# A change to a kernel

A Trainium2 kernel in raw Bass. Each change is traced through the code before it is run; then its result is given, and at the end why.

## The inputs

From the reference program:

~~~python
D_MODEL = 2048
BATCH = 1
SEQ = 256
DEPTH = 1
CHUNK = 64
N_MIXERS = 4
CONV_KERNEL = 31
LN_EPS = 1e-5
RWKV_HEAD_DIM = 64
RWKV_HEADS = D_MODEL // RWKV_HEAD_DIM
DECAY_LORA = 96
AAA_LORA = 96
GATE_LORA = 256
GN_EPS = 64e-5
SHORT_KERNEL = 3
FOX_HEAD_DIM = 128
FOX_HEADS = D_MODEL // FOX_HEAD_DIM
Q_BLOCK = 128
D_FF = 4 * D_MODEL
RMS_EPS = 1e-6
D_MIX = D_MODEL
D_POOL = D_MIX // 2
POOL_WINDOWS = (2, 4, 8, 16)
N_POOL_GROUPS = len(POOL_WINDOWS)
POOL_GROUP = D_POOL // N_POOL_GROUPS
D_ATTN = D_MIX - D_POOL
N_HEADS = 8
HEAD_DIM = D_ATTN // N_HEADS
IDX_HEADS = 16
IDX_DIM = 64
INDEXER_SCALE = (IDX_HEADS * IDX_DIM) ** -0.5
MAX_TOPK = 256
N_BUCKETS = 32
MAX_DISTANCE = 128
PEER_HEADS = 8
PEER_KEYS = 128
N_EXPERTS = PEER_KEYS * PEER_KEYS
PEER_QDIM = 256
PEER_HALF = PEER_QDIM // 2
PEER_TOPK = 16
PEER_CHUNK = 128
ALPHA = (2 * DEPTH) ** 0.25
BETA = (8 * DEPTH) ** -0.25
NEG_INF = -1e30
D_IN = sum(SPLIT_SIZES)
_drawn_inputs = setup_inputs
def setup_inputs(seed=0):
    out = dict(first_inputs(seed))
    for name, value in second_inputs(seed + 1).items():
        if name != "x":
            out[name + "_2"] = value
    return out
def setup_inputs(seed=0):
    import zlib
    import numpy as np
    out = dict(_drawn_inputs(seed))
    spreads = {}
    factors = {'norm1_g': 3.041,
     'cc_b_in': 3.117,
     'cc_ln_g': 2.944,
     'cc_ln_b': 3.298,
     'ln2_b_2': 2.79,
     'norm2_g': 3.358,
     'cc_dw_b': 3.354,
     'cc_b_out': 3.996}
    for name, (base, spread) in spreads.items():
        noise = np.random.default_rng([zlib.crc32(name.encode()), seed]).standard_normal(out[name].shape)
        drawn = base * np.exp(spread * noise) if base else spread * noise
        out[name] = __import__('jax').numpy.asarray(drawn.astype(out[name].dtype))
    for name, factor in factors.items():
        out[name] = (out[name] * factor).astype(out[name].dtype)
    return out
~~~

## The kernel

This version passes the check below. Parts that the changes do not touch are left out, as marked.

~~~python
from contextlib import ExitStack
import concourse.bass as bass
from concourse import mybir
F32 = mybir.dt.float32
F32R = mybir.dt.float32r
U32 = mybir.dt.uint32
ACT = mybir.ActivationFunctionType
ALU = mybir.AluOpType
AX = mybir.AxisListType.X
P = 128
TOK = 256
NT = TOK // P
D = 2048
KT = D // P
D_FF = 4 * D
# ... lines 16 to 31 left out
PEER_HEADS = 8
PEER_TOPK = 16
KEYS = 128
SLOTS = PEER_HEADS * PEER_TOPK
RING = 8
# ... lines 37 to 40 left out
REST = D - DENSE
V_SLOTS = 5
V_ROWS = 6
G_IN, G_OUT, G_MLP, G_PROJ, G_MIX, G_QRY, G_END = 0, 8, 12, 44, 54, 58, 62
SUBS = 8
PARTS = 4
PART = TOK // 2 // PARTS
HALF = SLOTS // 2
SHARE = HALF // PARTS
PART_ROWS = ("s0 s1 s2 s3 r0 r1 r2 r3 " * 2
             + "s0 s1 s2 s3 x1 x2 r2 r3 " * 2
# ... lines 52 to 57 stand in the diff
C_ID, C_ONE, C_IOTA, C_CAUSAL, C_CNT, C_HOT, C_ALPHA, C_END = 0, 128, 256, 384, 896, 1920, 2304, 2432
V_N1, V_N2, V_FIN, V_BV, V_BG, V_DWB, V_LNG, V_LNB, V_BOUT, V_L1G, V_L1B, V_PSC, V_END = (
    0, 16, 32, 48, 64, 80, 96, 112, 128, 144, 160, 176, 184)
PROJ_ORDER = (8, 9, 0, 1, 4, 5, 2, 3, 6, 7)
CHOSEN = ((0, 0, 0), (1, 0, 0), (0, 0, 1), (1, 0, 1), (0, 1), (0, 2), (0, 3), (1, 1), (1, 2), (1, 3))
SCORED = ((0, 0, 0), (1, 0, 0), (0, 0, 1), (1, 0, 1), (0, 1), (1, 1), (0, 2), (1, 2), (0, 3), (1, 3))
def build(nc, a, out):
    with ExitStack() as ctx:
        def sem(name):
            return ctx.enter_context(nc.semaphore(name))
        def at(name, offset, shape, dtype=F32):
            return nc.alloc_sbuf_tensor_at(name, [shape[0], *shape[1:]], dtype, offset=offset)
        KB = 1024
        base = (nc.sbuf_base + 63) // 64 * 64
        o_x, o_t, o_ah, o_al = base, base + 16 * KB, base + 32 * KB, base + 48 * KB
# ... lines 73 to 75 left out
        X = at("X", o_x, [P, KT, TOK])
        T = at("T", o_t, [P, KT, TOK])
        fold = T[:, KT - 4:KT]
        A = at("A", o_ah, [P, 2, KT, TOK], F32R)
        assert o_al == o_ah + KT * TOK * 4
# ... lines 81 to 86 left out
        VT = at("VT", o, [P, V_END]); o += V_END * 4
        dwT = at("dwT", o, [P, KT, 32]); o += KT * 32 * 4
# ... lines 89 to 94 left out
        ident = cst[:, C_ID:C_ID + P]
        ones = cst[:, C_ONE:C_ONE + P]
        alpha_id = cst[:, C_ALPHA:C_ALPHA + P]
        xnat = at("xnat", o_z + 16 * KB, [P, NT, D])
        xsc = at("xsc", o_z + 32 * KB, [P, NT, D])
# ... lines 100 to 158 left out
        eid = at("eid", o, [P, NT, SLOTS], U32); o += KB
        o_gate = o
        gate = at("gate", o, [P, NT, SLOTS]); o += KB
        dots = at("dots", o, [P, NT, SLOTS]); o += KB
# ... lines 163 to 166 left out
        ering = at("ering", o, [P, 2, RING], U32); o += 64
# ... lines 168 to 172 left out
        pick = at("pick", o, [P, PARTS, P]); o += 2 * KB
# ... lines 174 to 188 left out
        def row(t, j):
            if j < RING // 2:
                return rows_split[:, j, :]
            return (rows_raw if t else rows_act)[:, j - RING // 2, :]
# ... lines 193 to 217 left out
        bank = [psum(f"bank{m}") for m in range(4)]
        misc = [psum(f"misc{m}") for m in range(4)]
# ... lines 220 to 229 left out
        consts_in, cst2_in, rows_in = sems("consts_in", "cst2_in", "rows_in")
# ... lines 231 to 234 left out
        rbB_ok, brow_ps, brow_ok, brow_out = sems("rbB_ok", "brow_ps", "brow_ok", "brow_out")
# ... lines 236 to 250 left out
        subk_in, subT_ps, subT_ok, hn_ps, hn_ok = sems("subk_in", "subT_ps", "subT_ok", "hn_ps", "hn_ok")
        key_ps, key_ok, gcen_ok, gexp_ok, eid_ok = sems(
            "key_ps", "key_ok", "gcen_ok", "gexp_ok", "eid_ok")
        row_in = sems(*[f"row_in{j}" for j in range(RING)])
        row_used, ering_ok, gelu_ok, coef_ok = sems("row_used", "ering_ok", "gelu_ok", "coef_ok")
        keyT_ps, keyT_ok, coefT_ps, coefT_ok, oh_ok, quad_ps, mat_ok = sems(
            "keyT_ps", "keyT_ok", "coefT_ps", "coefT_ok", "oh_ok", "quad_ps", "mat_ok")
        key_neg_ok = sem("key_neg_ok")
        zsum_ok = sem("zsum_ok")
        half_ok, half_ps = n_hi["ln1"], n_op["ln1"]
        vhi_ok, vlo_ok, ghi_ok, glo_ok, piece_used, vring_ok = sems(
            "vhi_ok", "vlo_ok", "ghi_ok", "glo_ok", "piece_used", "vring_ok")
        v_in = part_in + [subk_in]
# ... lines 264 to 269 stand in the diff
            def __call__(self, instruction, hold=True):
                instruction.then_inc(self.semaphore, 1)
                self.count += 1
                if hold:
                    self.engine.wait_ge(self.semaphore, self.count)
        w_conv = a["cc_w_in"][0].rearrange("(k p) (h g n) -> g p k h n", p=P, h=2, n=256)
        w_co = a["cc_w_out"][0].rearrange("(k p) (g n) -> g p k n", p=P, n=512)
        w_1 = a["mlp_w1"][0].rearrange("(k p) (q g n) -> q g p k n", p=P, q=4, n=512)
        w_2 = a["mlp_w2"][0].rearrange("(q k p) (g n) -> q g p k n", p=P, q=4, n=512)
# ... lines 279 to 288 left out
        def _(sp):
            def conv_chunk(c, g):
                for half in range(2):
                    sp.dma_start(raw[:, c, :, 256 * half:256 * half + 256],
                                 w_conv[bass.ds(g, 1), :, 4 * c:4 * c + 4, half, :]
                                 .rearrange("o p k n -> (o p) k n")).then_inc(raw_in[c], 16)
            def chunk(c, view, g, G):
                sp.wait_ge(lo_done, G * SUBS + (2 * c + 2 - SUBS))
                sp.dma_start(raw[:, c, :, :], view[bass.ds(g, 1), :, 4 * c:4 * c + 4, :]
                             .rearrange("o p k n -> (o p) k n")).then_inc(raw_in[c], 16)
            sp.dma_start(cst[:, 0:C_CAUSAL], a["table"][:, 0:C_CAUSAL]).then_inc(BT_in, 16)
            for c in range(4):
                cols = slice(c * D // 4, (c + 1) * D // 4)
# ... lines 302 to 305 left out
            sp.dma_start(cst[:, C_CAUSAL:C_END], a["table"][:, C_CAUSAL:C_END]).then_inc(cst2_in, 16)
# ... lines 307 to 344 left out
            def load_gains():
                sp.wait_ge(glo_ok, KEYS // 2)
                for i, name in enumerate(("ln2_g", "ln2_b")):
                    sp.dma_start(gb[i][:], a[name].broadcast_to([P, D])).then_inc(gb_in, 16)
            sp.wait_ge(row_used, RING + TOK // 2 + HALF + 3 * SHARE)
            value_rows(0, 0)
            sp.wait_ge(row_used, RING + NT * SLOTS)
# ... lines 352 to 358 left out
            for t in range(NT):
                for half in range(2):
                    cols = slice(half * D // 2, (half + 1) * D // 2)
# ... lines 362 to 365 left out
        def _(pool):
# ... lines 367 to 372 left out
            def centred_and_summed():
                pool.wait_ge(n_meansb["lnc"], 1)
                for first, end in ((0, 4), (4, 8), (8, 12), (12, 14)):
                    if first == 12:
                        pool.wait_ge(conv_step, 7 * CONV_STEPS)
                    nc.gpsimd.tensor_tensor(Z[:, first:end, :], Z[:, first:end, :],
                                            mean_sb[:].unsqueeze(1).broadcast_to([P, end - first, TOK]), ALU.add
                                            ).then_inc(n_cent["lnc"], 1)
                for n, (first, end, other) in enumerate(((0, 4, 4), (0, 4, 8), (0, 2, 2), (0, 1, 1))):
# ... lines 382 to 388 left out
            def gather(table, t, first, n):
                with pool.Fori(0, n // (2 * RING)) as r:
                    for half in range(2):
                        nc.gpsimd.tensor_copy(ering[:, half, :],
                                              eid[:, t, bass.ds((2 * r + half) * RING + first % SLOTS, RING)]
                                              ).then_inc(ering_ok, 1)
                        pool.wait_ge(ering_ok, 2 * r + (half + 1 + first // RING))
                        for j in range(RING):
                            pool.wait_ge(row_used, (2 * r + half) * RING + (first + j + 1))
                            pool.sem_inc(passed, 1)
# ... lines 399 to 404 stand in the diff
                    pool.wait_ge(eid_ok, CHOSEN.index((t, 0, h)) + 1)
# ... lines 406 to 412 stand in the diff
                half = N // RING % 2
                if n % RING == 0:
                    nc.gpsimd.tensor_copy(ering[:, half, :], part_eid[:, n:n + RING]).then_inc(ering_ok, 1)
                    pool.wait_ge(ering_ok, N // RING + 1)
                if name == "x3":
                    pool.wait_ge(alpha_ps, 1)
                    pool.wait_ge(rest_ok, 1)
                if name == "x4":
                    pool.wait_ge(alpha_ps, 2)
                before = [m for m in range(n) if PART_ROWS[m] == name]
                pool.wait_ge(row_used, RING + max([N - RING] + [SLOTS + HALF + m for m in before]) + 1)
                pool.indirect_dma_start(part_row[name], None, a["peer_u"][0],
                                        bass.IndirectOffsetOnAxis(ering[:, half, n % RING:n % RING + 1], 0)
                                        ).then_inc(row_in[n % RING], 16)
            def value_rows(N, half, first, n):
                for j in range(first, first + n):
                    pool.sem_inc(passed, 1)
                    pool.wait_ge(row_used, N * RING + (j + 1))
                    pool.sem_inc(passed, 1)
                    pool.indirect_dma_start(vrow[j], None, a["peer_v"][0],
                                            bass.IndirectOffsetOnAxis(ering[:, half, j:j + 1], 0),
                                            element_offset=DENSE).then_inc(row_in[j], 16)
            def value_experts(Q, half, t):
                nc.gpsimd.tensor_copy(ering[:, half, :], eid[:, t, bass.ds((Q - t * (SLOTS // RING)) * RING, RING)]
                                      ).then_inc(vring_ok, 1)
                pool.wait_ge(vring_ok, Q + 1)
            V_FIRST = NT * SLOTS // RING
            pool.wait_ge(row_used, RING + NT * SLOTS)
            value_experts(0, 0, 0)
            value_rows(V_FIRST, 0, 0, V_ROWS)
            pool.wait_ge(mat_ok, 2 + 2 * SLOTS // 4)
            value_rows(V_FIRST, 0, V_ROWS, RING - V_ROWS)
            value_experts(1, 1, 0)
            value_rows(V_FIRST + 1, 1, 0, RING)
            pairs = SLOTS // RING // 2
            for t in range(NT):
                with pool.Fori(1 if t == 0 else pairs, pairs * (t + 1)) as r:
                    for half in range(2):
                        value_experts(2 * r + half, half, t)
                        value_rows(2 * r + (half + V_FIRST), half, 0, RING)
        @block.tensor
        def _(pe):
# ... lines 455 to 485 left out
            def mean_of_sum(ready, value, done):
                pe.wait_ge(ready, value)
                nc.tensor.matmul(misc[0][:, 0:TOK], ones, tile_sum[:], start=True, stop=True).then_inc(done, 1)
            for m in range(4):
                pe.sem_inc(bank_free[m], 1)
            def turn_vectors():
                pe.wait_ge(consts_in, 16 * 11)
# ... lines 493 to 495 left out
            def turn_taps():
                pe.wait_ge(rows_in, 32)
                pe.wait_ge(n_out["rms1"], KT)
# ... lines 499 to 524 left out
            def bias_rows(first, end):
                def work():
                    pe.wait_ge(n_out["rms1"], KT)
                    pe.wait_ge(cst2_in, 16)
# ... lines 529 to 600 left out
            def tail_columns():
                pe.wait_ge(wt_in, 64)
                pe.wait_ge(n_out["rms3"], 2 * KT)
# ... lines 604 to 718 left out
            def tokens_turned(first):
                for r in range(first, first + 4):
                    if r >= 4:
                        pe.wait_ge(key_ok, SCORED.index((r % 2, 2 + (r - 4) // 2)) + 1)
# ... lines 723 to 736 left out
            def second_head():
                pe.wait_ge(bank_free[3], G_QRY + 2)
                pe.wait_ge(hn_ok, 4)
                for t in range(NT):
                    score(misc[2 + t], t, 2, 2)
            def key_scores(g):
                def work():
                    pe.wait_ge(bank_free[3], G_QRY + g + 2)
                    pe.wait_ge(hn_ok, 4)
                    if g != 2:
                        pe.wait_ge(key_ok, SCORED.index((1, g - 2) if g == 3 else (1, 0, 1)) + 1)
# ... lines 748 to 750 left out
            def first_queries(*tiles):
                for m in tiles:
                    pe.wait_ge(bank_free[m], G_QRY + 1)
                for k in range(KT):
                    pe.wait_ge(n_out["ln1"], 2 * (k // 2) + 2)
                    pe.wait_ge(raw_in[k // 4], (G_QRY + 9) * 16)
                    for m in tiles:
# ... lines 758 to 761 left out
                        if k == KT - 1:
                            last.then_inc(bank_done[m], 1)
            def queries(g, hooks):
                for s in range(SUBS):
# ... lines 766 to 769 left out
                    elif s == 0:
                        pe.wait_ge(wq_t_in, 16 + 16 * (g // 2 + 1))
                    elif s == 4:
                        pe.wait_ge(wq_z_in, 64 + 32 * (g // 2 + 1))
                    for m in range(4):
                        if s == 0:
                            pe.wait_ge(bank_free[m], G_QRY + g + 1)
                        for k in range(2):
                            kt = 2 * s + k
                            last = nc.tensor.matmul(bank[m][:, 0:TOK],
                                                    query_weight(g, kt)[:, m * P:(m + 1) * P],
                                                    X[:, kt, :], start=(kt == 0), stop=(kt == KT - 1))
# ... lines 782 to 787 left out
            pe.wait_ge(key_ok, SCORED.index((1, 0, 0)) + 1)
# ... lines 789 to 794 left out
            key_scores(3)()
            tokens_turned(4)
            pe.sem_inc(quad_ps, 2)
            pe.sem_inc(piece_used, 2 * PIECES)
            def turn_keys(t):
                pe.wait_ge(eid_ok, CHOSEN.index((t, 3)) + 1)
                for k in range(2):
                    last = nc.tensor.transpose(misc[t][:, k * P:(k + 1) * P], eijs[:, t, k, :], ident)
                last.then_inc(keyT_ps, 1)
# ... lines 804 to 809 stand in the diff
                    last = nc.tensor.matmul(acc[t][c][:, 0:CUTS[c + 1] - CUTS[c]], alpha_id,
                                            hnat[:, t, CUTS[c]:CUTS[c + 1]], start=True, stop=False)
                last.then_inc(alpha_ps, 1)
            def part_tokens(q):
                for c in range(4):
                    pe.wait_ge(hn_ok, 9 + max(4 * q + c - 1, 0))
                    nc.tensor.matmul((bank[2], misc[1])[c % 2][:], pick[:, q, :], hnat[:, 1, 512 * c:512 * c + 512],
                                     start=True, stop=True).then_inc(hn_ps, 1)
            def to_parts(src, at_col, n):
                pe.wait_ge(half_ok, n)
                for q in range(PARTS):
                    last = nc.tensor.matmul(bank[3][:, at_col + q * HALF:at_col + (q + 1) * HALF], pick[:, q, :], src,
                                            start=True, stop=True)
                last.then_inc(half_ps, 1)
            def part_weights(q):
                pe.wait_ge(coef_ok, 3 + q)
                pe.wait_ge(mat_ok, 2 + min(TOK // 2 // 4 + q * PART // 4, EARLY_STEPS + 1))
                nc.tensor.matmul(misc[2][:, 0:PART], coef[:, 1, :], ident[:, q * PART:(q + 1) * PART], start=True, stop=False)
                nc.tensor.matmul(misc[2][:, 0:PART], part_coef[:], stack[:], start=False, stop=True).then_inc(coefT_ps, 1)
            def quads(first, rounds):
                with pe.Fori(first, first + rounds) as r:
                    for h in range(2):
                        q = 2 * r + h
                        if 2 * first < EARLY_STEPS:
                            pe.wait_ge(oh_ok, 13 * q + 13)
                        else:
                            pe.wait_ge(oh_ok, 5 * q + (8 * EARLY_STEPS + 5))
                        pe.wait_ge(mat_ok, q + 1)
                        for i in range(4):
# ... lines 839 to 849 stand in the diff
            quads(0, 8)
            to_parts(eid_half[:], 0, 1)
            quads(8, 8)
            to_parts(gate[:, 1, HALF:SLOTS], 256, 2)
            pe.wait_ge(hn_ok, 13)
            turn_keys(1)
            pe.wait_ge(keyT_ok, 1)
            part_tokens(1)
            for q in range(2):
                part_weights(q)
                part_tokens(2 + q)
                if q:
                    pe.wait_ge(half_ok, 3)
                    pe.wait_ge(hn_ok, 9 + 4 * PARTS)
# ... lines 864 to 866 left out
            pe.wait_ge(coefT_ok, PARTS)
            quads(24, 1)
            part_weights(3)
            pe.wait_ge(coefT_ok, 1 + PARTS)
            quads(25, 7)
            pe.wait_ge(mat_ok, 2 + 2 * SLOTS // 4)
            nc.tensor.transpose(misc[3][:, 0:P], coefT[:, 1, :], ident).then_inc(coefT_ps, 1)
            def products(i, c, t, stop=False):
                cols = slice(CUTS[c], CUTS[c + 1])
# ... lines 876 to 881 left out
            for i in range(KEYS):
                pe.wait_ge(glo_ok, i + 1)
                pe.wait_ge(vlo_ok, i + 1)
                if i < KEYS - 1:
# ... lines 886 to 889 left out
                    continue
# ... lines 891 to 894 left out
        def _(act):
            def round_sub(G, s, raw_count):
# ... lines 897 to 904 left out
                nc.scalar.copy(w_hi[:, s % 4], raw[:, s // 2, 2 * (s % 2):2 * (s % 2) + 2, :]).then_inc(hi_done, 1)
# ... lines 906 to 927 left out
            def rms_tiles(n, g, base):
                for m in range(4):
                    k = 4 * g + m
                    act.wait_ge(n_out[n], k + 1)
                    nc.scalar.copy(A_hi[:, k, :], T[:, k, :]).then_inc(n_hi[n], 1)
                    if base + k >= 4:
                        act.wait_ge(ssq_ok, base + k - 3)
                    nc.scalar.activation(xsq[:, m, :], X[:, k, :], ACT.Square).then_inc(n_sq[n], 1)
# ... lines 936 to 942 left out
            act.dma_start(rb[:], a["rel_bias"]).then_inc(rows_in, 16)
            act.dma_start(dwn[0:4 * TAPS, :], a["cc_dw"][0].rearrange("j (c n) -> (j c) n", c=4)).then_inc(rows_in, 16)
# ... lines 945 to 948 left out
            for c in range(4):
                act.wait_ge(part_in[c], 16)
                nc.scalar.activation(T[:, 2 * c:2 * c + 2, :], xnat[:, 0, 512 * c:512 * c + 512].rearrange("p (k n) -> p k n", k=2),
                                     ACT.Square, accum_out=xstat[:, 0, c:c + 1]).then_inc(xsq_ok, 1)
            act.wait_ge(warm_xeps_ok, 2)
            nc.scalar.activation(xstat[:, :, 6], xstat[:, :, 5], ACT.Sqrt).then_inc(xsq_ok, 1)
            for r in range(8):
                if r == 3:
                    act.wait_ge(vt_ps, 1)
                    nc.scalar.copy(VT[:], bank[0][:, 0:V_END]).then_inc(vt_ok, 1)
                act.wait_ge(x_ps, r + 1)
                nc.scalar.copy(X[:, 2 * r:2 * r + 2, :], x_banks[r][:].rearrange("p (k t) -> p k t", k=2)).then_inc(x_ok, 1)
            for s in range(2):
                round_sub(0, s, 32)
            for r in range(8):
# ... lines 964 to 966 left out
                nc.scalar.copy(A_hi[:, 2 * r:2 * r + 2, :], T[:, 2 * r:2 * r + 2, :]).then_inc(n_hi["rms1"], 1)
            def tap_diagonals(g, taps):
                for i in range(2):
                    for j in taps:
                        nc.scalar.activation(diag[:, i, j, :], ident, ACT.Copy,
                                             scale=dwT[:, bass.ds(2 * g + i, 1), j:j + 1].rearrange("p o j -> p (o j)")
                                             ).then_inc(diag_ok, 1)
            def sigmoids(g):
                for i in range(2):
                    act.wait_ge(bank_done[i], g + 1)
                    act.wait_ge(bank_free[2 + i], g + 1)
                    act.sem_inc(passed, 1)
                    nc.scalar.activation(sig[:, i, :], bank[i][:, 0:TOK], ACT.Sigmoid,
                                         bias=VT[:, bass.ds(V_BG + i + 2 * g, 1)]).then_inc(bank_free[i], 1)
            def gates(g):
                sigmoids(g)
                if not (isinstance(g, int) and g == 0):
                    act.wait_ge(taps_ps, 2 * g)
                    act.sem_inc(passed, 1)
# ... lines 986 to 990 left out
            def bias_rows_out(first, end):
                for h in range(first, end):
                    act.wait_ge(brow_ps, h + 1)
                    nc.scalar.copy(brow[:, h, :], misc[h % 3][:, 0:384]).then_inc(brow_ok, 1)
# ... lines 995 to 1004 left out
            act.dma_start(scratch.rearrange("(h p x) -> p h x", p=P, x=384), brow[:]).then_inc(brow_out, 16)
# ... lines 1006 to 1030 left out
            for c, (first, end) in enumerate(CHUNKS):
                act.wait_ge(n_out["lnc"], c + 1)
                for k in range(first, end):
                    nc.scalar.activation(T[:, k, :], Z[:, k, :], ACT.Silu, bias=VT[:, V_LNB + k:V_LNB + k + 1],
                                         scale=VT[:, V_LNG + k:V_LNG + k + 1]).then_inc(silu_ok, 1)
                act.wait_ge(silu_ok, end)
                nc.scalar.copy(B_hi[:, first:end, :], T[:, first:end, :]).then_inc(n_hi["lnc"], 1)
# ... lines 1038 to 1048 left out
            def fold_banks(G):
                for m in range(4):
                    act.wait_ge(bank_done[m], G + 1)
                    act.sem_inc(passed, 1)
                    nc.scalar.copy(fold[:, m, :], bank[m][:, TOK:2 * TOK]).then_inc(fold_ok, 1)
# ... lines 1054 to 1083 left out
            def small_weights():
                take_root("rms3")
                act.wait_ge(n_op["rms3"], KT)
                act.wait_ge(n_mean["rms3"], 1)
                act.wait_ge(brow_out, 16)
# ... lines 1089 to 1100 left out
            def tail():
                act.wait_ge(tail_ps, 1)
                nc.scalar.copy(kw[:], misc[0][0:IDX_DIM + IDX_HEADS, 0:TOK]).then_inc(tail_ok, 1)
                round_sub(G_PROJ + 2, 3, landed(G_PROJ + 2))
                act.wait_ge(tail_ps, 2)
                act.wait_ge(n_op["rms3"], KT)
                nc.scalar.copy(kidx[:], misc[2][:, 0:TOK]).then_inc(tail_ok, 1)
# ... lines 1108 to 1122 left out
            def values(i):
                for kb in range(NT):
                    act.wait_ge(v_ps, 2 * i + kb + 1)
                    nc.scalar.copy(vnat[:, kb, 512 * i:512 * i + 512], misc[2 + kb][:]).then_inc(v_ok, 1)
# ... lines 1127 to 1144 left out
            for p in range(2):
                act.wait_ge(pm_ok, 4 * p + 4)
                nc.scalar.copy(A_hi[:, 4 * p:4 * p + 4, :], proj[:, 4 * p:4 * p + 4, :]).then_inc(pm_hi, 1)
# ... lines 1148 to 1168 left out
            def query_out(g, m):
                act.wait_ge(bank_done[m], G_QRY + g + 1)
                nc.scalar.copy(qh[:, 4 * (g % 2) + m, :], bank[m][:, 0:TOK]).then_inc(bank_free[m], 1)
# ... lines 1172 to 1174 left out
            def head_scores(h):
                for t in range(NT):
                    act.wait_ge(key_ps, SCORED.index((t, 0, h)) + 1)
                    scores(misc[2 * h + t], t, 2 * h, 2)
            def group_scores(g):
                for t in range(NT):
                    act.wait_ge(key_ps, SCORED.index((t, g)) + 1)
                    scores(misc[2 * (g % 2) + t], t, 4 * g, 4)
            def tokens_out(first):
                for r in range(first, first + 4):
                    act.wait_ge(hn_ps, r + 1)
                    nc.scalar.copy(hnat[:, r // 4, 512 * (r % 4):512 * (r % 4) + 512], misc[r % 4][:]).then_inc(hn_ok, 1)
# ... lines 1187 to 1189 left out
            nc.scalar.copy(subT[:], misc[3][:, 0:2 * P].rearrange("p (i k) -> p i k", i=2)).then_inc(subT_ok, 1)
# ... lines 1191 to 1202 left out
            def hot_quad(t, r, h):
                q, first = 2 * r + (h + 32 * t), 8 * r + 4 * h
                act.wait_ge(quad_ps, q + 1)
                act.sem_inc(passed, 1)
                for k in range(2):
                    for i in range(4):
                        nc.scalar.activation(hot[:, h, k, i, :], cst[:, C_IOTA:C_IOTA + KEYS], ACT.Abs,
                                             bias=neg_key[:, k, bass.ds(first + i, 1)]).then_inc(oh_ok, 1)
                act.wait_ge(oh_ok, 13 * q + 8)
                act.sem_inc(passed, 1)
# ... lines 1213 to 1215 left out
                act.sem_inc(passed, 1)
                for i in range(4):
                    nc.scalar.activation(hot[:, h, 0, i, :], hot[:, h, 0, i, :], ACT.Copy,
                                         scale=coefT[:, t, bass.ds(first + i, 1)]).then_inc(oh_ok, 1)
            def weights_out(t, q, r, h):
                act.wait_ge(quad_ps, 2 * r + (h + 8 * q + 32 * t + 3))
                act.sem_inc(passed, 1)
                nc.scalar.copy(wmat[:, t * PARTS + q, :, bass.ds(8 * r + 4 * h, 4)].rearrange("p i n -> p n i"),
# ... lines 1224 to 1232 left out
            def weigh(t, first, end):
                act.wait_ge(row_used, RING + SLOTS * t + end)
                nc.scalar.activation(gelu[:, t, first:end], dots[:, t, first:end], ACT.Gelu).then_inc(gelu_ok, 1)
            def part_gelu(q):
                weigh(1, HALF + q * SHARE, HALF + (q + 1) * SHARE)
            def part_coefT(q):
                act.wait_ge(coefT_ps, 2 + q)
                nc.scalar.copy(coefT[:, 1, q * PART:(q + 1) * PART], misc[2][:, 0:PART]).then_inc(coefT_ok, 1)
            def part_tokens_out(q):
                for c in range(4):
                    act.wait_ge(hn_ps, 8 + 4 * q + c + 1)
                    nc.scalar.copy(hpart[q % 2][:, 512 * c:512 * c + 512], (bank[2], misc[1])[c % 2][:]).then_inc(hn_ok, 1)
            def keys_out(t):
                act.wait_ge(keyT_ps, t + 1)
                nc.scalar.mul(neg_key[:], misc[t][:, 0:2 * P].rearrange("p (s n) -> p s n", s=2), -1.0).then_inc(key_neg_ok, 1)
                if t:
                    nc.scalar.copy(keyT[:], misc[t][:, 0:2 * P].rearrange("p (s n) -> p s n", s=2)).then_inc(keyT_ok, 1)
                act.wait_ge(key_neg_ok, t + 1)
            def soft(t):
                act.wait_ge(gcen_ok, t + 1)
                nc.scalar.activation(gate[:, t, :], gate[:, t, :], ACT.Exp).then_inc(gexp_ok, 1)
            def value_high(i, cols):
                if cols.start == 0:
                    act.wait_ge(v_in[i % V_SLOTS], 16 * (i // V_SLOTS) + 32)
                    act.wait_ge(piece_used, PIECES * i + 2)
                nc.scalar.copy(v_hi[i % 2][:, cols], v_raw[:, i % V_SLOTS, cols]).then_inc(vhi_ok, 1)
# ... lines 1259 to 1270 stand in the diff
            act.sem_inc(mat_ok, 2)
            act.wait_ge(coefT_ok, 1)
            for h in range(2):
                hot_quad(0, 0, h)
            for q in range(3):
                part_quads(0, q, True)
            soft(1)
            load_table(ACT.Gelu, 4)
            part_quads(0, 3, False)
            keys_out(1)
            weigh(1, 0, HALF)
            act.wait_ge(eid_ok, len(CHOSEN))
            part_tokens_out(1)
            for q in range(2):
                part_gelu(q)
                part_coefT(q)
                part_tokens_out(2 + q)
# ... lines 1288 to 1292 left out
            early, late = slice(0, EARLY), slice(EARLY, DENSE)
            act.wait_ge(row_used, RING + last_use("x2") + 1)
# ... lines 1295 to 1305 left out
            act.wait_ge(mat_ok, 2 + 2 * SLOTS // 4)
# ... lines 1307 to 1311 left out
            act.wait_ge(coefT_ps, 2 + PARTS)
            nc.scalar.copy(coef[:, 1, :], misc[3][:, 0:P]).then_inc(coefT_ok, 1)
# ... lines 1314 to 1322 left out
        def _(dve):
# ... lines 1324 to 1348 left out
            def reciprocal_root(n, ps, eps, done):
                dve.wait_ge(done, 1)
# ... lines 1351 to 1374 left out
            dve.sem_inc(rsq_ok, 4)
            dve.sem_inc(row_used, RING)
# ... lines 1377 to 1386 left out
            V.tensor_scalar(xstat[:, :, 5], xstat[:, :, 4], 1.0 / D, RMS_EPS, ALU.mult, ALU.add).then_inc(warm_xeps_ok, 1)
            dve.wait_ge(xsq_ok, 4 * NT + 1)
            step(V.reciprocal(xstat[:, :, 7], xstat[:, :, 6]))
            for half in range(2):
                cols = slice(half * D // 2, (half + 1) * D // 2)
                for t in range(NT):
                    V.tensor_scalar(xsc[:, t, cols], xnat[:, t, cols], xstat[:, t, 7:8], None, ALU.mult).then_inc(xsc_ok, 1)
# ... lines 1394 to 1398 left out
            for r in range(8):
                dve.wait_ge(x_ps, r + 9)
                for i in range(2):
                    k = 2 * r + i
                    V.tensor_scalar(T[:, k, :], misc[r % 4][:, i * TOK:(i + 1) * TOK], VT[:, V_N1 + k:V_N1 + k + 1],
                                    None, ALU.mult).then_inc(n_out["rms1"], 1)
# ... lines 1405 to 1407 left out
            dve.wait_ge(rows_in, 32)
            V.tensor_copy(rbB[:], rb[:].unsqueeze(2).broadcast_to([BUCKETS, HEADS, P])).then_inc(rbB_ok, 1)
# ... lines 1410 to 1415 left out
            def convolve(g, first, steps, mean_out=False):
# ... lines 1417 to 1422 left out
                for n in range(steps):
# ... lines 1424 to 1436 left out
                    elif j < TAPS:
                        V.scalar_tensor_tensor(z if j == TAPS - 1 else partial, upad[:, i, j:j + TOK], tap(g, i, j),
                                               partial, ALU.mult, ALU.add).then_inc(conv_step, 1)
# ... lines 1440 to 1449 left out
            dve.sem_inc(conv_step, 2)
            convolve(7, LAST_TAPS, LAST_STEPS)
            def conv_scaled(c):
                first, end = CHUNKS[c]
                V.tensor_tensor(Z[:, first:end, :], Z[:, first:end, :], over_tiles(rstd[:], end - first),
                                ALU.mult).then_inc(n_out["lnc"], 1)
            dve.wait_ge(brow_out, 16)
# ... lines 1457 to 1467 left out
            def folded(q, G, g, late):
                for m in range(4):
                    dve.wait_ge(fold_ok, q * 32 + (16 * late + 4 * g + m + 1))
                    V.tensor_tensor(sq[:, m, :], bank[m][:, 0:TOK], fold[:, m, :], ALU.add).then_inc(bank_free[m], 1)
            def mlp_in(q):
                for g in range(4):
                    G = q * 8 + (G_MLP + g)
                    folded(q, G, g, 0)
                    for m in range(4):
                        dve.wait_ge(relu_ok, q * 16 + (4 * g + m + 1))
                        V.tensor_tensor(sq[:, m, :], relu[:, m, :], relu[:, m, :], ALU.mult).then_inc(rsq_ok, 1)
# ... lines 1479 to 1505 left out
            def read_out(i):
# ... lines 1507 to 1513 left out
                dve.sem_inc(proj_ok, 4)
            def accumulate(b, heads, fill, before=0):
                nk = P * (b + 1)
                per = 512 // nk
                for i, h in enumerate(heads):
# ... lines 1519 to 1522 left out
                    V.scalar_tensor_tensor(score[:, 0:nk], misc[n % 4][:, (i % per) * nk:(i % per + 1) * nk],
                                           widx[:, b, h:h + 1], score[:, 0:nk] if before + i else causal(b),
                                           ALU.mult, ALU.add).then_inc(idx_acc, 1)
# ... lines 1526 to 1540 left out
            for k in range(KT):
                V.scalar_tensor_tensor(X[:, k, :], X[:, k, :], VT[:, V_FIN + k:V_FIN + k + 1], misc[3][:, 0:TOK],
                                       ALU.mult, ALU.mult).then_inc(n_out["rms3"], 1)
# ... lines 1544 to 1546 left out
            V.tensor_scalar(widx[:], misc[1][:, 0:TOK].rearrange("p (t n) -> p t n", t=NT)[:, :, IDX_DIM:IDX_DIM + IDX_HEADS],
                            IDX_SCALE, None, ALU.mult).then_inc(tail_ok, 1)
            dve.wait_ge(tail_ok, 3)
            dve.wait_ge(cst2_in, 16)
# ... lines 1551 to 1580 left out
            def softmax_in(b, fills):
                nk, l = P * (b + 1), L[b][:]
                per = 512 // nk
                for h in range(HEADS):
                    dve.wait_ge(lg_ps, fills + h // per + 1)
                    V.scalar_tensor_tensor(L[b][:, h, :], misc[h // per][:, (h % per) * nk:(h % per + 1) * nk],
                                           P ** -0.5, BT[:, h, TOK - nk:TOK], ALU.mult, ALU.add).then_inc(lg_ok, 1)
# ... lines 1588 to 1610 left out
            for n, (b, i) in enumerate(((1, 0), (0, 0), (1, 1), (0, 1))):
# ... lines 1612 to 1615 left out
                if n % 2:
                    dve.wait_ge(att_lo, n + 1)
                    dve.sem_inc(mix_op, 2)
            running, minus_mean = misc[3][:, 0:TOK], misc[0][:, TOK:2 * TOK]
            step(V.memset(running, 0.0))
            for g in range(3):
                for m in range(4):
# ... lines 1623 to 1625 left out
                    V.tensor_tensor(xk, bank[m][:, 0:TOK], xk, ALU.add).then_inc(bank_free[m], 1)
# ... lines 1627 to 1650 left out
            for m in range(4):
# ... lines 1652 to 1654 left out
                V.tensor_tensor(xk, bank[m][:, 0:TOK], xk, ALU.add).then_inc(bank_free[m], 1)
            def mix_scaled(c):
                first, end = CHUNKS[c]
                step(V.tensor_tensor(X[:, first:end, :], X[:, first:end, :], over_tiles(rstd[:], end - first), ALU.mult))
                for k in range(first, end):
                    V.tensor_scalar(X[:, k, :], X[:, k, :], VT[:, V_L1G + k:V_L1G + k + 1],
                                    VT[:, V_L1B + k:V_L1B + k + 1], ALU.mult, ALU.add).then_inc(n_out["ln1"], 1)
# ... lines 1662 to 1672 left out
            def choose(t, g, *head):
                dve.wait_ge(key_ok, SCORED.index((t, g, *head)) + 1)
# ... lines 1675 to 1681 left out
                step(V.tensor_tensor(cand[:, 0:n, :].rearrange("p h (i j) -> p h i j", i=16),
                                     v[:, :, 0, :].unsqueeze(3).broadcast_to(four),
                                     v[:, :, 1, :].unsqueeze(2).broadcast_to(four), ALU.add))
# ... lines 1685 to 1689 left out
                step(V.tensor_tensor(onehot[:, :, 0:16 * n, :], bijf[:, :, 0:16 * n].unsqueeze(3).broadcast_to([P, 2, 16 * n, 16]),
                                     cst[:, C_IOTA:C_IOTA + 16].unsqueeze(1).unsqueeze(1).broadcast_to([P, 2, 16 * n, 16]),
                                     ALU.is_equal))
                pf = posf[:, 0:2 * n, :].rearrange("p (h s) i -> p h s i", s=2)
                for s in range(2):
                    oh = onehot[:, s, 0:16 * n].rearrange("p (h k) i -> p h k i", h=n)
                    step(V.tensor_tensor(oh, oh, pf[:, :, s, :].unsqueeze(2).broadcast_to(four), ALU.mult), hold=s)
                mine = slice(16 * first, 16 * (first + n))
                step(V.tensor_reduce(eijs[:, t, :, mine], onehot[:, :, 0:16 * n, :], AX, ALU.add))
                step(V.scalar_tensor_tensor(eidf[:, 0:16 * n], eijs[:, t, 0, mine], float(KEYS), eijs[:, t, 1, mine],
                                            ALU.mult, ALU.add))
                V.tensor_copy(eid[:, t, mine], eidf[:, 0:16 * n]).then_inc(eid_ok, 1)
                b3 = best[:, 0:16 * n].rearrange("p (h k) -> p h k", k=16)
                step(V.tensor_tensor(gate[:, t, mine].rearrange("p (h k) -> p h k", k=16), b3,
                                     b3[:, :, 0:1].broadcast_to([P, n, 16]), ALU.subtract))
            def gates(t):
                g3 = gate[:, t, :].rearrange("p (h k) -> p h k", k=16)
                dve.wait_ge(gexp_ok, t + 1)
                step(V.tensor_reduce(gsum[:, t, :], g3, AX, ALU.add))
# ... lines 1709 to 1718 stand in the diff
                                               accum_out=dots[:, t, r * RING + j:r * RING + j + 1]
                                               ).then_inc(row_used, 1)
            iota = cst[:, C_IOTA:C_IOTA + KEYS]
            def part_dots(q, first, n):
                dve.wait_ge(hn_ok, 9 + 4 * (q + 1))
                for i in range(q * SHARE + first, q * SHARE + first + n):
                    N = SLOTS + HALF + i
                    dve.wait_ge(row_in[i % RING], 16 * (N // RING) + 16)
                    V.tensor_tensor_reduce(out=part_row[PART_ROWS[i]], in0=part_row[PART_ROWS[i]], in1=hpart[q % 2][:],
                                           scale=1.0, scalar=0.0, op0=ALU.mult, op1=ALU.add,
                                           accum_out=dots[:, 1, HALF + i:HALF + i + 1]).then_inc(row_used, 1)
            def membership():
                step(V.tensor_reduce(member[:], ident.rearrange("p (b n) -> p b n", b=PARTS), AX, ALU.add), hold=False)
                step(V.tensor_reduce(stack[:], ident.rearrange("p (b n) -> p n b", b=PARTS), AX, ALU.add), hold=False)
                step(V.memset(coef[:, 1, HALF:SLOTS], 0.0), hold=False)
                step(V.memset(part_coef[:], 0.0))
                V.tensor_scalar(rest[:], hnat[:, :, DENSE:D], ALPHA, None, ALU.mult).then_inc(rest_ok, 1)
            def experts_to_parts():
                step(V.scalar_tensor_tensor(eid_half[:], eijs[:, 1, 0, HALF:SLOTS], float(KEYS), eijs[:, 1, 1, HALF:SLOTS],
                                            ALU.mult, ALU.add))
                dve.sem_inc(half_ok, 1)
            def of_members(col):
                return V.tensor_tensor(part_gate[:], bank[3][:, col:col + 256].rearrange("p (q b s) -> p q b s", q=PARTS, b=PARTS),
                                       member[:].unsqueeze(1).unsqueeze(3).broadcast_to([P, PARTS, PARTS, SHARE]), ALU.mult)
            def experts_in_parts():
                dve.wait_ge(half_ps, 1)
                step(of_members(0))
                step(V.tensor_reduce(eid_half[:].rearrange("p (q s) -> p q s", q=PARTS),
                                     part_gate[:].rearrange("p q b s -> p q s b"), AX, ALU.add))
                V.tensor_copy(part_eid[:], eid_half[:]).then_inc(eid_ok, 1)
            def gates_in_parts():
                dve.wait_ge(half_ps, 2)
                step(of_members(256))
                dve.sem_inc(half_ok, 1)
            def one_hots(r):
                for h in range(2):
                    q = 2 * r + (h + 32)
                    dve.wait_ge(quad_ps, q + 1)
                    V.tensor_tensor(hot[:, h, 1], iota.unsqueeze(1).broadcast_to([P, 4, KEYS]),
                                    keyT[:, 1, bass.ds(8 * r + 4 * h, 4)].unsqueeze(2)
                                    .broadcast_to([P, 4, KEYS]), ALU.is_equal).then_inc(oh_ok, 1)
                    for i in range(4):
                        V.tensor_scalar(hot[:, h, 0, i, :], iota,
                                        keyT[:, 0, bass.ds(8 * r + (4 * h + i), 1)],
                                        coefT[:, 1, bass.ds(8 * r + (4 * h + i), 1)],
                                        ALU.is_equal, ALU.mult).then_inc(oh_ok, 1)
            def coefficients(t, n):
                dve.wait_ge(gelu_ok, t + 1)
                V.tensor_tensor(coef[:, t, 0:n], gelu[:, t, 0:n], gate[:, t, 0:n], ALU.mult).then_inc(coef_ok, 1)
            def part_coefficients(q):
# ... lines 1769 to 1771 left out
                V.tensor_tensor(part_coef[:, HALF:SLOTS].rearrange("p (b s) -> p b s", b=PARTS), part_gate[:, q],
                                gelu[:, 1, mine].unsqueeze(1).broadcast_to([P, PARTS, SHARE]), ALU.mult).then_inc(coef_ok, 1)
# ... lines 1774 to 1782 left out
            def gathered(n):
                j, N, t = n % RING, NT * rounds + n // RING, n // SLOTS
                dve.wait_ge(row_in[j], 16 * N + 16)
                dve.wait_ge(row_used, N * RING + (RING + j))
                V.scalar_tensor_tensor(rest[:, t, :], vrow[j], coef[:, t, n % SLOTS:n % SLOTS + 1],
                                       rest[:, t, :], ALU.mult, ALU.add).then_inc(row_used, 1)
# ... lines 1789 to 1791 left out
            dve.wait_ge(hn_ok, 4)
# ... lines 1793 to 1800 left out
            dve.sem_inc(gcen_ok, 1)
# ... lines 1802 to 1805 left out
            dve.wait_ge(hn_ok, 8)
# ... lines 1807 to 1812 left out
            dve.sem_inc(gcen_ok, 1)
# ... lines 1814 to 1819 left out
            dve.sem_inc(half_ok, 1)
# ... lines 1821 to 1834 left out
            dve.wait_ge(coefT_ok, PARTS)
# ... lines 1836 to 1840 left out
            dve.wait_ge(coefT_ok, 1 + PARTS)
# ... lines 1842 to 1844 left out
            dve.wait_ge(coef_ok, 2 + PARTS)
            for i in range(KEYS):
                if i == KEYS // NT:
                    dve.wait_ge(coefT_ok, 2 + PARTS)
# ... lines 1849 to 1864 left out
            def norm_out(t, half):
# ... lines 1866 to 1875 left out
                V.scalar_tensor_tensor(y[:, t, cols], y[:, t, cols], f[:, 4:5], gb[1][:, cols],
                                       ALU.mult, ALU.add).then_inc(y_ok, 1)
            dve.wait_ge(row_used, (NT + 2) * (SLOTS // RING) * RING + RING)
# ... lines 1879 to 1909 left out
def kernel(**inputs):
# ... lines 1911 to 1922 left out
    args["table"] = nc.dram_tensor("in_table", table.shape, F32, kind="ExternalInput").ap()
# ... lines 1924 to 1927 left out
~~~

## The check

Each version is built for the chip and then run in the instruction-level simulator with its race detector on. The run must end, and the outputs must be finite and agree with the reference within bounds. A version can fail by a data race, a semaphore race, a deadlock, NaN or inf, wrong values, a read of memory that it has not written, or a refusal by the build. The simulator fills memory that was never written with NaN and refuses most reads of bytes that still belong to an earlier tile.

## Change 1, to the kernel above

~~~diff
--- before.py
+++ after.py
@@ -52,6 +52,8 @@
              + "s0 s1 s2 s3 x1 x2 x3 s0 s1 s2 s3 x1 x2 x3 x4 s0 "
              + "s1 s2 s3 x1 x2 x3 x4 s0 s1 s2 s3 x1 x3 x4 s0 s1").split()
 EARLY_STEPS = TOK // 2 // 4 + 2 * PART // 4
+PART_TOKENS_AT = 10
+PE_ROWS = [(r, j) for r in range(4, SLOTS // RING - 1) for j in (3, 7) if (r, j) != (4, 3)]
 SHIFT_TILES = 12
 TO_MEAN = -KT / SHIFT_TILES
 CHUNKS = ((0, 2), (2, 4), (4, 8), (8, 12), (12, 16))
@@ -264,6 +266,12 @@
         alpha_ps, rest_ok, mixed_ok = sems("alpha_ps", "rest_ok", "mixed_ok")
         gb_in, var_ok, rt_ok, y_ok, y_out = sems("gb_in", "var_ok", "rt_ok", "y_ok", "y_out")
         wq_t_in, wq_z_in = poolw_in, wt_in
+        turned_ps, turned_ok, pe_dot_ps, pe_dot_ok = cst2_in, brow_out, rows_in, consts_in
+        TURNED_PS, TURNED_OK, PE_DOT_PS, PE_DOT_OK = 16, 16, 32, 16 * 11
+        rowT = at("rowT", o_t, [P, 2, D])
+        turn_banks = (bank[0], bank[1], bank[3], misc[0])
+        def pe_dot(n):
+            return misc[2 + n % 2][:, n // 2 % 4 * P:n // 2 % 4 * P + P]
         class Steps:
             def __init__(self, engine, semaphore):
                 self.engine, self.semaphore, self.count = engine, semaphore, 0
@@ -399,6 +407,17 @@
                             pool.indirect_dma_start(row(t, j), None, table,
                                                     bass.IndirectOffsetOnAxis(ering[:, half, j:j + 1], 0)
                                                     ).then_inc(row_in[j], 16)
+            def shared_rounds(first, n):
+                for N in range(first, first + n):
+                    nc.gpsimd.tensor_copy(ering[:, N % 2, :], eid[:, 0, N * RING:N * RING + RING]).then_inc(ering_ok, 1)
+                    pool.wait_ge(ering_ok, N + 1)
+                    for j in range(RING):
+                        pool.wait_ge(row_used, N * RING + j + 1)
+                        if (N - 1, j) in PE_ROWS:
+                            pool.wait_ge(turned_ps, TURNED_PS + 4 * (PE_ROWS.index((N - 1, j)) + 1))
+                        pool.indirect_dma_start(row(0, j), None, a["peer_u"][0],
+                                                bass.IndirectOffsetOnAxis(ering[:, N % 2, j:j + 1], 0)
+                                                ).then_inc(row_in[j], 16)
             for t in range(NT):
                 pool.wait_ge(bank_done[3], G_END if t else G_QRY)
                 for h in range(2):
@@ -406,7 +425,10 @@
                     gather(a["peer_u"][0], t, t * SLOTS + h * SLOTS // 8, SLOTS // 8)
                 for g in range(1, 2 if t else 4):
                     pool.wait_ge(eid_ok, CHOSEN.index((t, g)) + 1)
-                    gather(a["peer_u"][0], t, t * SLOTS + g * SLOTS // 4, SLOTS // 4)
+                    if t == 0:
+                        shared_rounds(4 * g, 4)
+                    else:
+                        gather(a["peer_u"][0], t, t * SLOTS + g * SLOTS // 4, SLOTS // 4)
             pool.wait_ge(eid_ok, len(CHOSEN) + 1)
             for n, name in enumerate(PART_ROWS):
                 N = SLOTS + HALF + n
@@ -804,6 +826,7 @@
             acc = ((bank[0], bank[1], misc[0]), (bank[2], bank[3], misc[1]))
             def turn_weights():
                 pe.wait_ge(coef_ok, 1)
+                pe.wait_ge(pe_dot_ok, PE_DOT_OK + 2)
                 nc.tensor.transpose(misc[2][:, 0:P], coef[:, 0, :], ident).then_inc(coefT_ps, 1)
             def alpha_tokens(t):
                 for c in range(PIECES):
@@ -839,11 +862,36 @@
                             last = nc.tensor.matmul(misc[2 + h][:, i * P:(i + 1) * P], hot[:, h, 1, i, :],
                                                     hot[:, h, 0, i, :], start=True, stop=True)
                         last.then_inc(quad_ps, 1)
+            def row_turned(n):
+                r, j = PE_ROWS[n]
+                pe.wait_ge(row_in[j], 16 * r + 16)
+                for c in range(4):
+                    if n:
+                        pe.wait_ge(turned_ok, TURNED_OK + 4 * (n - 1) + c + 1)
+                    for i in range(4):
+                        d = slice((4 * c + i) * P, (4 * c + i + 1) * P)
+                        last = nc.tensor.transpose(turn_banks[c][:, i * P:(i + 1) * P], row(0, j)[:, d], ident)
+                    last.then_inc(turned_ps, 1)
+            def row_dots(n):
+                if n >= 8:
+                    r, j = PE_ROWS[n - 8]
+                    pe.wait_ge(row_used, RING + (r + 1) * RING + j + 1)
+                for k in range(KT):
+                    if k % 4 == 0:
+                        pe.wait_ge(turned_ok, TURNED_OK + 4 * n + k // 4 + 1)
+                    last = nc.tensor.matmul(pe_dot(n), rowT[:, n % 2, k * P:(k + 1) * P], X[:, k, 0:P],
+                                            start=(k == 0), stop=(k == KT - 1))
+                last.then_inc(pe_dot_ps, 1)
             for m in range(4):
                 pe.wait_ge(bank_free[m], G_END + 1)
             pe.wait_ge(hn_ok, 8)
+            for n, (r, j) in enumerate(PE_ROWS):
+                if (r, j) == (PART_TOKENS_AT, 3):
+                    part_tokens(0)
+                row_turned(n)
+                row_dots(n)
+            pe.wait_ge(turned_ok, TURNED_OK + 4 * len(PE_ROWS))
             turn_keys(0)
-            part_tokens(0)
             pe.wait_ge(key_neg_ok, 1)
             alpha_tokens(0)
             turn_weights()
@@ -1259,12 +1307,23 @@
             def weights_high(i):
                 act.wait_ge(piece_used, PIECES * i + 3)
                 nc.scalar.copy(g_hi[:, i % 2].rearrange("p t (q n) -> p (t q) n", q=PARTS), wmat[:, :, i, :]).then_inc(ghi_ok, 1)
-            act.wait_ge(eid_ok, CHOSEN.index((0, 3)) + 1)
-            nc.scalar.copy(pick[:].rearrange("p q (b n) -> p q b n", b=PARTS), ident.rearrange("p (q n) -> p q n", q=PARTS)
-                           .unsqueeze(2).broadcast_to([P, PARTS, PARTS, PART])).then_inc(hn_ok, 1)
-            part_tokens_out(0)
-            soft(0)
+            def row_turned_out(n):
+                if n >= 2:
+                    act.wait_ge(pe_dot_ps, PE_DOT_PS + n - 1)
+                for c in range(4):
+                    act.wait_ge(turned_ps, TURNED_PS + 4 * n + c + 1)
+                    nc.scalar.copy(rowT[:, n % 2, 512 * c:512 * c + 512], turn_banks[c][:]).then_inc(turned_ok, 1)
+            for n, (r, j) in enumerate(PE_ROWS):
+                if (r, j) == (PART_TOKENS_AT, 3):
+                    act.wait_ge(eid_ok, CHOSEN.index((0, 3)) + 1)
+                    nc.scalar.copy(pick[:].rearrange("p q (b n) -> p q b n", b=PARTS),
+                                   ident.rearrange("p (q n) -> p q n", q=PARTS)
+                                   .unsqueeze(2).broadcast_to([P, PARTS, PARTS, PART])).then_inc(hn_ok, 1)
+                    part_tokens_out(0)
+                    soft(0)
+                row_turned_out(n)
             keys_out(0)
+            act.wait_ge(pe_dot_ok, PE_DOT_OK + 2)
             weigh(0, 0, SLOTS)
             act.wait_ge(coefT_ps, 1)
             nc.scalar.copy(coefT[:, 0, :], misc[2][:, 0:P]).then_inc(coefT_ok, 1)
@@ -1709,10 +1768,23 @@
                 step(V.reciprocal(gsum[:, t, :], gsum[:, t, :]))
                 step(V.tensor_tensor(g3, g3, gsum[:, t, :].unsqueeze(2).broadcast_to([P, PEER_HEADS, 16]), ALU.mult))
             rounds = SLOTS // RING
+            def pe_row_dot(n, done):
+                r, j = PE_ROWS[n]
+                dve.wait_ge(pe_dot_ps, PE_DOT_PS + n + 1)
+                V.tensor_tensor_reduce(out=pe_dot(n), in0=pe_dot(n), in1=ident, scale=1.0, scalar=0.0,
+                                       op0=ALU.mult, op1=ALU.add,
+                                       accum_out=dots[:, 0, r * RING + j:r * RING + j + 1]).then_inc(*done)
             def expert_dots(t, first, n):
                 for r in range(first, first + n):
                     N = r + t * rounds
                     for j in range(RING):
+                        if t == 0 and (r - 1, j) in PE_ROWS:
+                            pe_row_dot(PE_ROWS.index((r - 1, j)), (row_used, 1) if (r, j) in PE_ROWS else (pe_dot_ok, 1))
+                        elif t == 0 and (r, j) in PE_ROWS:
+                            dve.wait_ge(row_used, RING + r * RING + j)
+                            dve.sem_inc(row_used, 1)
+                        if t == 0 and (r, j) in PE_ROWS:
+                            continue
                         dve.wait_ge(row_in[j], 16 * N + 16)
                         V.tensor_tensor_reduce(out=row(t, j), in0=row(t, j), in1=hnat[:, t, :], scale=1.0,
                                                scalar=0.0, op0=ALU.mult, op1=ALU.add,
~~~

### Trace

1. The hunks, in order.
- Constants: `PART_TOKENS_AT = 10`; `PE_ROWS` takes r 4..14, j 3 and 7, without (4,3).
- Aliases: `turned_ps`=cst2_in (base 16), `turned_ok`=brow_out (16), `pe_dot_ps`=rows_in (32), `pe_dot_ok`=consts_in (176). `rowT` lies over T; `turn_banks` are bank 0, 1, 3 and misc[0]; `pe_dot` lies in misc[2] and misc[3].
- Pool: `shared_rounds` replaces `gather` for t=0, g=1..3.
- PE: `turn_weights` gains a wait; `row_turned` and `row_dots` are added; `part_tokens(0)` moves into their loop.
- ACT: `row_turned_out` is added; pick, `part_tokens_out(0)` and `soft(0)` move to (10,3).
- DVE: `pe_row_dot` is added, and `expert_dots` skips PE rows.

2. Indices. (4,7) is n=0, (5,3) is 1, (5,7) is 2, (10,3) is 11, (14,7) is 20, giving 21 rows. A dot for (r,j) is made at DVE slot (r+1,j). It increments row_used unless (r+1,j) is outside the list, which happens only at (15,3) and (15,7). So pe_dot_ok gains exactly 2, matching `PE_DOT_OK + 2`.

3. Does row_used stay one count per slot? At (4,7), (3,7) is not a PE row, so the `elif` waits for 8+32+7=47 and adds one, making 48. At (5,3) it waits for 51 and makes 52. At (5,7) `pe_row_dot(0)` adds the one and `continue` skips the ordinary dot. At (15,3) the dot adds to pe_dot_ok and the ordinary dot adds to row_used. Each slot adds one. The sequencer increments are held by waits for every earlier engine increment, so they cannot overtake.

4. Can Pool overwrite a row that PE still reads? Gather (5,7) waits for row_used 48, which no longer proves that row (4,7) was read. It also waits for turned_ps 16+4=20, after the four groups of transposes of n=0. At (15,7) it waits for 16+84=100, all 21 rows. The full row is read by then. PE waits row_in[7] >= 80 for n=0 and row_in[3] >= 96 for n=1; the next increment of either semaphore needs the turned wait, so no other DMA fills the count.

5. Index ring: round 6 overwrites half 0, read by the round 4 gathers. Round 5, j=7, waited for turned(4,7), which follows row_in[7]; the other slots are covered by their row_used waits. The wait `ering_ok` N+1 gives 5 for N=4, as the old formula did. Round 16 of token tile 1 overwrites half 0 after round 15 waited for (14,3) and (14,7). Closed.

6. The four borrowed semaphores. The printed uses are one 16-increment DMA on cst2_in and one on brow_out, two on rows_in, and a wait of 176 on consts_in. The new increments are single-engine: PE, ACT, PE, DVE. PE waits printed earlier cover cst2_in, rows_in and consts_in; ACT waits on brow_out 16. An old wait at 16, 32 or 176 is already satisfied before the additions. The producers of consts_in are left out.

7. Transposes. The first writes follow `bank_free[m]` >= 63 and hn_ok >= 8, so the ACT readers of bank 0..3 and misc[0] are done. For n=1, c=0, PE waits for turned_ok 17, ACT's copy of that bank from n=0; for n=20, c=3, it waits for 16+76+4=96. Each transpose pairs an fp32-sized row with `ident`, and the output is [128,128]. ACT reads only after `turned_ps` 16+4n+c+1. The row views' declarations are left out.

8. rowT holds 2*2048*4=16384 bytes, as T does. Query weights read from T precede the transposes on PE; matmuls complete in program order, as the Trainium skill states under TensorE. ACT writes rowT only after turned_ps, hence after those reads. The reuse at n=2 waits for pe_dot_ps 33, which is dots(0) done; at n=20 it waits for 51, dots(18) done. PE waits for turned_ok 16+4n+1 up to +4 before each group of four matmuls. Other tensors laid over T or X in this phase have left-out declarations.

9. Values. The matmul forms row^T blocks against X[:,k,0:128]; its diagonal is the dot of partition p's expert row with token p. Tile 0 of X is the source of hnat[0]. The mask with ident and the add reduction give that diagonal in column r*8+j of dots. One tensor input in PSUM and one in SBUF, fp32 out, is legal for VectorE.

10. Are the dots in misc[2] and misc[3] safe? Reuse at n=8 waits for row_used 8+40+8=56, the completion of `pe_row_dot(0)` at (5,7); n=20 waits on row (10,7), slot (11,7). The bytes are ordered. The bank is another question. n=0 and n=2 both use misc[2], columns 0..127 and 128..255. `row_dots(2)` needs gather (5,7), which needs row_used 48 and turned_ps 20, neither of which follows `pe_row_dot(0)`. So no semaphore orders DVE's access to columns 0..127 against PE's write of 128..255. The Trainium skill's PSUM page says different addresses in one bank and quadrant still collide.

11. Can that overlap in time? At the start DVE waits at (5,7); once pe_dot_ps reaches 33 it works on a 128-element dot. PE must first handle n=1, while the gather for n=2, released by turned_ps 20, needs more than 2 µs and then 16 transposes come before its matmuls. In the steady state gather (r+1,j) starts after slot (r,j), and DVE needs seven 2048-element dots before slot (r+1,j), about 2 µs each, so PE usually finishes n+2 first. n+4 needs row_used for slot (r+1,j), so it follows the dot of n. An actual collision looks unlikely, though the order is one of timing alone.

12. Deadlock? PE at n=11 runs part_tokens(0), and ACT at n=11 waits for eid_ok 7, choose (0,3), then gcen_ok 1. Pool's rounds 12..15 also need that choice. DVE would block only if it reached round 11 before choosing (0,3); its call order is left out. ACT has finished copies 0..10, and PE's waits name earlier slots. The printed waits form no cycle.

13. The tail. `turn_keys(0)` writes misc[0] after turned_ok 16+84=100, when ACT has read everything. `alpha_tokens(0)` uses bank 0, bank 1 and misc[0], after key_neg_ok. `turn_weights` writes misc[2] after pe_dot_ok 178, when the last two dots are done and, DVE being FIFO, all others. `weigh(0,0,SLOTS)` waits for both 178 and row_used 136, so all 128 columns exist. part_tokens(0) touches only bank[2] and misc[1]; its hn_ok 9 still comes from the pick copy, and pick precedes its first matmul.

14. Weighing. Slots, rows, rowT, turn banks and dot bytes are all ordered by printed waits. The riskiest access is `row_dots(n)` against `pe_row_dot(n - 2)` in one PSUM bank: bytes are closed by the n-8 row_used wait, the bank only by timing. A checker that demands order per bank would report a data race; one that looks at bytes or real overlap would not. Next comes the unseen tenancy of T and X. The forecast is a pass, with a data race as the main alternative.

Verdict before the run: it passes the check (chance of passing: 66 in 100).

### Result

The version failed with a data race.

~~~text
PsumBankConflict: PSUM bank conflict (core 0): PE WRITE(misc2) and the earlier DVE WRITE(misc2) both use PSUM bank 6, partitions 0-31, and nothing orders them: the earlier instruction is DVE instruction #1617 and engine PE is only synchronized with DVE instructions through #1604.
Prior Instruction I-18899 : DVE TENSOR_TENSOR_REDUCE wait:S[rows_in]>=33 out=[dt.float32@misc2_set:[[512, 128], [1, 128]], dt.float32@dots_123_set+39:[[256, 128], [1, 1]]] in=[dt.float32@misc2_set:[[512, 128], [1, 128]], dt.float32@cst_55_set:[[2432, 128], [1, 128]], 0, 1] isa_opcode=174 verify=True op_name=TENSOR_TENSOR_REDUCE rd1_en=True subdim=0 shape=CustomDveShape.TTSS imm2=0.0 row=1 perf_max=0 stateful=False 
Current Instruction I-7584 :  PE Matmult wait:S[brow_out]>=25 out=[dt.float32@misc2_set+128:[[512, 128], [1, 128]]] in=[dt.float32@X_49_set:[[4096, 128], [1, 128]], dt.float32@rowT_165_set:[[4096, 128], [1, 128]]] start_tensor_calc=True stop_tensor_calc=False tile_size=(128, 128) tile_position=(0, 0) 
~~~

## Trying a fix

Step 10 found this: the PE write waits for `brow_out` 25, so it is `row_dots(2)`; the DVE write waits for `rows_in` 33 and fills column 39, so it is `pe_row_dot(0)`. Both use bank 6. Each `row_dots(n)` must wait for dot n-2, not n-8.

~~~diff
--- before.py
+++ after.py
@@ -874,6 +874,6 @@
                     last.then_inc(turned_ps, 1)
             def row_dots(n):
-                if n >= 8:
-                    r, j = PE_ROWS[n - 8]
+                if n >= 2:
+                    r, j = PE_ROWS[n - 2]
                     pe.wait_ge(row_used, RING + (r + 1) * RING + j + 1)
                 for k in range(KT):
~~~

For n=2 the wait is `row_used` 56, raised by `pe_row_dot(0)`; for n=20 it is 128, slot (14,7), raised by dot 18. Every named dot raises `row_used`, and DVE reaches it needing only dots up to n-2, so the printed waits form no cycle. The new stall could deadlock only if a left-out DVE wait sits early in the rounds. The unseen tenants of T and X may hide a second fault. Chance of passing: 80 in 100.

The patched version passed the check.

The run confirms that ordering `row_dots(n)` after dot n-2 removes the race, and no second fault showed; it does not prove the unseen tenants of T and X, and the patched version was not run on a chip. The patch cures the fault with the edge that two banks need. "Each `row_dots(n)`" is too wide: n=0 and n=1 have no dot n-2. PE gives up overlapping same-bank dots, so the four column ranges in `pe_dot` no longer serve reuse.

## Why change 1 failed

The rule that decides the case is on the Trainium skill's PSUM page: TensorE and VectorE on one bank and quadrant must be ordered, even at disjoint columns. Before the change the printed dots of tile 0 read rows and `hnat` from SBUF, so this pair in `misc[2]` and `misc[3]` did not exist. On a chip, an overlap in time raises a collision error and can return wrong data or drop a write. Neither version was run on a chip, so whether the two meet there is not known.

The trace in hindsight. Step 10 found the exact pair and wrote that "no semaphore orders DVE's access to columns 0..127 against PE's write of 128..255". Step 11 then set it aside because an "actual collision looks unlikely", and step 14 left "the bank only by timing" yet forecast a pass. The assumption was that the race detector might look only at real overlap or bytes. The stated check fails a version by "a data race", and nothing in it says that distance in time or disjoint bytes excuse a missing order.

Step 11 also miscounted the DVE work before slot (r+1,j). In the steady state the seven slots between hold six 2048-element dots and one short `pe_row_dot`, because PE rows are skipped. Its remark that n+4 follows the dot of n is right, but that left n+2 in the same bank without an edge, which the patched version supplies.

To carry over. When two of PE, ACT and DVE share PSUM scratch cut into columns, require an order by semaphores between their accesses for each bank and 32-partition quadrant that both touch, not for each column range. A distance in time is no substitute for that order.
